# RMS row sums in the MLP and gate norms moved from a plain fp32 ones-matmul to a pair of f32r matmuls over split halves

A Trainium2 kernel in raw Bass, reviewed for correctness before it was run.

## The reference

~~~python
import math
import jax, jax.numpy as jnp
from jax import lax
import numpy as np
D_MODEL = 2048
BATCH = 1
SEQ = 256
DEPTH = 2
DEC_BATCH = 1
DEC_SEQ = 64
PAST_LEN = 512
CHUNK = 64
QBLOCK = 128
HEAD_DIM = 64
MIX_WIDTH = D_MODEL
GROUP_WIDTH = MIX_WIDTH // 4
A_HEADS = GROUP_WIDTH // HEAD_DIM
A_KV_HEADS = 2
A_WINDOW = 128
A_WIN_CHUNKS = A_WINDOW // CHUNK
B_HEADS = 4
B_QK_DIM = 64
B_V_DIM = GROUP_WIDTH // B_HEADS
C_HEADS = 8
C_Q_RANK = 384
C_KV_RANK = 128
C_NOPE = 64
C_ROPE = 32
C_V_DIM = GROUP_WIDTH // C_HEADS
ROPE_THETA = 10000.0
D_HEADS = 8
D_HEAD_DIM = GROUP_WIDTH // D_HEADS
D_FF = 4 * D_MODEL
PLE_DIM = 256
NORM_EPS = 1e-6
NEG = -1e30
IN_SPLITS = (A_HEADS * HEAD_DIM, A_KV_HEADS * HEAD_DIM, A_KV_HEADS * HEAD_DIM,
             B_HEADS * 2 * B_QK_DIM, B_HEADS * 2 * B_QK_DIM, B_HEADS * B_V_DIM,
             C_Q_RANK, C_KV_RANK, C_ROPE,
             D_HEADS * D_HEAD_DIM, D_HEADS * D_HEAD_DIM, D_HEADS * D_HEAD_DIM, D_HEADS)
IN_WIDTH = sum(IN_SPLITS)
kernel_name = 'hybrid_stream_encoder_step'
def rms_norm(x, g):
    xf = x.astype(jnp.float32)
    y = xf * lax.rsqrt(jnp.mean(xf * xf, axis=-1, keepdims=True) + NORM_EPS)
    return (y * g.astype(jnp.float32)).astype(x.dtype)
def alibi_slopes(n):
    return jnp.asarray(2.0 ** (-8.0 * np.arange(1, n + 1) / n), dtype=jnp.float32)
def apply_rope(x, pos):
    half = x.shape[-1] // 2
    inv = ROPE_THETA ** (-jnp.arange(half, dtype=jnp.float32) / half)
    ang = pos.astype(jnp.float32)[:, None] * inv
    ang = ang.reshape(ang.shape[0], *([1] * (x.ndim - 3)), half)
    cos, sin = jnp.cos(ang), jnp.sin(ang)
    x1 = x[..., :half].astype(jnp.float32)
    x2 = x[..., half:].astype(jnp.float32)
    return jnp.concatenate([x1 * cos - x2 * sin, x2 * cos + x1 * sin], axis=-1).astype(x.dtype)
def map_query_blocks(fn, *arrays):
    t = arrays[0].shape[1]
    if t <= QBLOCK or t % QBLOCK:
        return fn(*arrays)
    nb = t // QBLOCK
    def split(a):
        return jnp.moveaxis(a.reshape(a.shape[0], nb, QBLOCK, *a.shape[2:]), 1, 0)
    out = lax.map(lambda args: fn(*args), tuple(split(a) for a in arrays))
    out = jnp.moveaxis(out, 0, 1)
    return out.reshape(out.shape[0], t, *out.shape[3:])
def window_attention(q, k, v, qpos, kpos, sinks, slopes):
    b, n, tq, h, d = q.shape
    kvh = k.shape[3]
    r = h // kvh
    qg = q.reshape(b, n, tq, kvh, r, d)
    s = jnp.einsum('bnqgrd,bnkgd->bngrqk', qg, k, preferred_element_type=jnp.float32) * (1.0 / math.sqrt(d))
    qc = (qpos // CHUNK)[:, :, None]
    kc = (kpos // CHUNK)[:, None, :]
    valid = (kpos[:, None, :] >= 0) & (kc <= qc) & (kc >= qc - A_WIN_CHUNKS)
    dist = jnp.abs(qpos[:, :, None] - kpos[:, None, :]).astype(jnp.float32)
    bias = -slopes.reshape(kvh, r)[None, :, :, None, None] * dist[:, None, None]
    s = jnp.where(valid[:, None, None], s + bias, NEG)
    sink = sinks.astype(jnp.float32).reshape(kvh, r, 1, 1)
    m = jnp.maximum(s.max(axis=-1, keepdims=True), sink)
    p = jnp.exp(s - m)
    p = p / (p.sum(axis=-1, keepdims=True) + jnp.exp(sink - m))
    o = jnp.einsum('bngrqk,bnkgd->bnqgrd', p.astype(v.dtype), v)
    return o.reshape(b, n * tq, h * d)
def diff_attention(q, k, v, qpos, kpos, lam, slopes):
    d = q.shape[-1]
    def block(qb, qpb):
        qp = qpb[0]
        s = jnp.einsum('bqhcd,bkhcd->bhcqk', qb, k, preferred_element_type=jnp.float32) * (1.0 / math.sqrt(d))
        valid = (kpos[None, :] // CHUNK) <= (qp[:, None] // CHUNK)
        dist = jnp.abs(qp[:, None] - kpos[None, :]).astype(jnp.float32)
        s = jnp.where(valid, s - slopes[:, None, None, None] * dist, NEG)
        a = jax.nn.softmax(s, axis=-1)
        w = a[:, :, 0] - lam * a[:, :, 1]
        return jnp.einsum('bhqk,bkhe->bqhe', w.astype(v.dtype), v)
    return map_query_blocks(block, q, qpos)
def mla_attention(q_nope, q_rope, k_nope, k_rope, v, qpos, kpos):
    scale = 1.0 / math.sqrt(q_nope.shape[-1] + q_rope.shape[-1])
    def block(qn, qr, qpb):
        qp = qpb[0]
        s = (jnp.einsum('bqhd,bkhd->bhqk', qn, k_nope, preferred_element_type=jnp.float32)
             + jnp.einsum('bqhd,bkd->bhqk', qr, k_rope, preferred_element_type=jnp.float32)) * scale
        valid = (kpos[None, :] // CHUNK) <= (qp[:, None] // CHUNK)
        a = jax.nn.softmax(jnp.where(valid, s, NEG), axis=-1)
        return jnp.einsum('bhqk,bkhe->bqhe', a.astype(v.dtype), v)
    return map_query_blocks(block, q_nope, q_rope, qpos)
def forgetting_attention(q, k, v, fq, fk, qpos, kpos):
    d = q.shape[-1]
    fk_t = jnp.moveaxis(fk, 1, 2)[:, :, None, :]
    def block(qb, fqb, qpb):
        qp = qpb[0]
        s = jnp.einsum('bqhd,bkhd->bhqk', qb, k, preferred_element_type=jnp.float32) * (1.0 / math.sqrt(d))
        s = s + (jnp.moveaxis(fqb, 1, 2)[:, :, :, None] - fk_t)
        valid = kpos[None, :] <= qp[:, None]
        a = jax.nn.softmax(jnp.where(valid, s, NEG), axis=-1)
        return jnp.einsum('bhqk,bkhe->bqhe', a.astype(v.dtype), v)
    return map_query_blocks(block, q, fq, qpos)
def trunk_layer(x, ple, past, li,
                g_mix, w_in, a_gq, a_gk, a_sinks,
                b_gq, b_gk, b_lq1, b_lk1, b_lq2, b_lk2, b_gout,
                c_gcq, c_wq_up, c_gckv, c_wkv_up, c_gqn, c_gkn, c_gqr, c_gkr,
                d_gq, d_gk, d_bf, w_out, g_mlp, w_up, w_down, g_ple, w_ple, w_ple_gate):
    bsz, t, _ = x.shape
    p_len = 0 if past is None else past[2].shape[1]
    qpos = p_len + jnp.arange(t)
    kpos = jnp.arange(p_len + t)
    h = rms_norm(x, g_mix)
    offs = np.cumsum(IN_SPLITS)[:-1].tolist()
    (aq, ak, av, bq, bk, bv, ccq, cckv, ckr, dq, dk, dv, dfl) = jnp.split(h @ w_in, offs, axis=-1)
    def with_past(i, new):
        return new if past is None else jnp.concatenate([past[i].astype(new.dtype), new], axis=1)
    aq = rms_norm(aq.reshape(bsz, t, A_HEADS, HEAD_DIM), a_gq)
    ak = rms_norm(ak.reshape(bsz, t, A_KV_HEADS, HEAD_DIM), a_gk)
    av = av.reshape(bsz, t, A_KV_HEADS, HEAD_DIM)
    slopes_a = alibi_slopes(A_HEADS)
    if past is None:
        nc = t // CHUNK
        wc = A_WIN_CHUNKS
        def band(z):
            zc = z.reshape(bsz, nc, CHUNK, *z.shape[2:])
            zp = jnp.pad(zc, ((0, 0), (wc, 0)) + ((0, 0),) * (zc.ndim - 2))
            return jnp.concatenate([zp[:, j:j + nc] for j in range(wc + 1)], axis=2)
        qp_a = jnp.arange(nc)[:, None] * CHUNK + jnp.arange(CHUNK)[None]
        kp_a = (jnp.arange(nc)[:, None] - wc) * CHUNK + jnp.arange((wc + 1) * CHUNK)[None]
        oa = window_attention(aq.reshape(bsz, nc, CHUNK, A_HEADS, HEAD_DIM), band(ak), band(av),
                              qp_a, kp_a, a_sinks, slopes_a)
        keep = min(A_WINDOW, t)
        new_ak, new_av = ak[:, t - keep:], av[:, t - keep:]
    else:
        lc = past[0].shape[1]
        k_all = jnp.concatenate([past[0].astype(ak.dtype), ak], axis=1)
        v_all = jnp.concatenate([past[1].astype(av.dtype), av], axis=1)
        kp_a = jnp.concatenate([p_len - lc + jnp.arange(lc), qpos])[None]
        oa = window_attention(aq[:, None], k_all[:, None], v_all[:, None], qpos[None], kp_a, a_sinks, slopes_a)
        new_ak, new_av = k_all[:, -lc:], v_all[:, -lc:]
    bq = rms_norm(bq.reshape(bsz, t, B_HEADS, 2, B_QK_DIM), b_gq)
    bk = rms_norm(bk.reshape(bsz, t, B_HEADS, 2, B_QK_DIM), b_gk)
    bv = bv.reshape(bsz, t, B_HEADS, B_V_DIM)
    lam_init = 0.8 - 0.6 * math.exp(-0.3 * li)
    lam = (jnp.exp(jnp.sum(b_lq1.astype(jnp.float32) * b_lk1.astype(jnp.float32)))
           - jnp.exp(jnp.sum(b_lq2.astype(jnp.float32) * b_lk2.astype(jnp.float32))) + lam_init)
    ob = diff_attention(bq, with_past(2, bk), with_past(3, bv), qpos[None], kpos, lam, alibi_slopes(B_HEADS))
    ob = (rms_norm(ob, b_gout) * (1.0 - lam_init)).reshape(bsz, t, GROUP_WIDTH)
    cq = (rms_norm(ccq, c_gcq) @ c_wq_up).reshape(bsz, t, C_HEADS, C_NOPE + C_ROPE)
    q_nope = rms_norm(cq[..., :C_NOPE], c_gqn)
    q_rope = apply_rope(rms_norm(cq[..., C_NOPE:], c_gqr), qpos)
    ckv = rms_norm(cckv, c_gckv)
    kr = apply_rope(rms_norm(ckr, c_gkr), qpos)
    ckv_all = with_past(4, ckv)
    kr_all = with_past(5, kr)
    kv = (ckv_all @ c_wkv_up).reshape(bsz, p_len + t, C_HEADS, C_NOPE + C_V_DIM)
    k_nope = rms_norm(kv[..., :C_NOPE], c_gkn)
    oc = mla_attention(q_nope, q_rope, k_nope, kr_all, kv[..., C_NOPE:], qpos[None], kpos)
    oc = oc.reshape(bsz, t, GROUP_WIDTH)
    dq = rms_norm(dq.reshape(bsz, t, D_HEADS, D_HEAD_DIM), d_gq)
    dk = rms_norm(dk.reshape(bsz, t, D_HEADS, D_HEAD_DIM), d_gk)
    dv = dv.reshape(bsz, t, D_HEADS, D_HEAD_DIM)
    logf = jax.nn.log_sigmoid(dfl.astype(jnp.float32) + d_bf.astype(jnp.float32))
    logf_all = logf if past is None else jnp.concatenate([past[8].astype(jnp.float32), logf], axis=1)
    cum_f = jnp.cumsum(logf_all, axis=1)
    od = forgetting_attention(dq, with_past(6, dk), with_past(7, dv), cum_f[:, p_len:], cum_f, qpos[None], kpos)
    od = od.reshape(bsz, t, GROUP_WIDTH)
    x = x + jnp.concatenate([oa, ob, oc, od], axis=-1) @ w_out
    x = x + jnp.square(jax.nn.relu(rms_norm(x, g_mlp) @ w_up)) @ w_down
    x = x + (ple.astype(x.dtype) @ w_ple) * jax.nn.sigmoid(rms_norm(x, g_ple) @ w_ple_gate)
    return x, (new_ak, new_av, bk, bv, ckv, kr, dk, dv, logf)
def setup_inputs(seed: int = 0) -> dict:
    key = jax.random.key(seed)
    ks = iter(jax.random.split(key, 64))
    def nrm(shape, scale=1.0):
        return jax.random.normal(next(ks), shape, jnp.float32) * scale
    def gain(n):
        return 1.0 + 0.02 * nrm((DEPTH, n))
    a_buf = min(A_WINDOW, PAST_LEN)
    return {
        'x_prompt': nrm((BATCH, SEQ, D_MODEL)),
        'x_sample': nrm((DEC_BATCH, DEC_SEQ, D_MODEL)),
        'p_prompt': nrm((DEPTH, BATCH, SEQ, PLE_DIM)),
        'p_sample': nrm((DEPTH, DEC_BATCH, DEC_SEQ, PLE_DIM)),
        'cache_a_k': nrm((DEPTH, DEC_BATCH, a_buf, A_KV_HEADS, HEAD_DIM)),
        'cache_a_v': nrm((DEPTH, DEC_BATCH, a_buf, A_KV_HEADS, HEAD_DIM)),
        'cache_b_k': nrm((DEPTH, DEC_BATCH, PAST_LEN, B_HEADS, 2, B_QK_DIM)),
        'cache_b_v': nrm((DEPTH, DEC_BATCH, PAST_LEN, B_HEADS, B_V_DIM)),
        'cache_c_kv': nrm((DEPTH, DEC_BATCH, PAST_LEN, C_KV_RANK)),
        'cache_c_krope': nrm((DEPTH, DEC_BATCH, PAST_LEN, C_ROPE)),
        'cache_d_k': nrm((DEPTH, DEC_BATCH, PAST_LEN, D_HEADS, D_HEAD_DIM)),
        'cache_d_v': nrm((DEPTH, DEC_BATCH, PAST_LEN, D_HEADS, D_HEAD_DIM)),
        'cache_d_logf': jax.nn.log_sigmoid(nrm((DEPTH, DEC_BATCH, PAST_LEN, D_HEADS)) + 2.0),
        'g_mix': gain(D_MODEL),
        'w_in': nrm((DEPTH, D_MODEL, IN_WIDTH), D_MODEL ** -0.5),
        'a_gq': gain(HEAD_DIM),
        'a_gk': gain(HEAD_DIM),
        'a_sinks': nrm((DEPTH, A_HEADS), 0.5),
        'b_gq': gain(B_QK_DIM),
        'b_gk': gain(B_QK_DIM),
        'b_lq1': nrm((DEPTH, B_QK_DIM), 0.1),
        'b_lk1': nrm((DEPTH, B_QK_DIM), 0.1),
        'b_lq2': nrm((DEPTH, B_QK_DIM), 0.1),
        'b_lk2': nrm((DEPTH, B_QK_DIM), 0.1),
        'b_gout': gain(B_V_DIM),
        'c_gcq': gain(C_Q_RANK),
        'c_wq_up': nrm((DEPTH, C_Q_RANK, C_HEADS * (C_NOPE + C_ROPE)), C_Q_RANK ** -0.5),
        'c_gckv': gain(C_KV_RANK),
        'c_wkv_up': nrm((DEPTH, C_KV_RANK, C_HEADS * (C_NOPE + C_V_DIM)), C_KV_RANK ** -0.5),
        'c_gqn': gain(C_NOPE),
        'c_gkn': gain(C_NOPE),
        'c_gqr': gain(C_ROPE),
        'c_gkr': gain(C_ROPE),
        'd_gq': gain(D_HEAD_DIM),
        'd_gk': gain(D_HEAD_DIM),
        'd_bf': 2.0 + 0.1 * nrm((DEPTH, D_HEADS)),
        'w_out': nrm((DEPTH, MIX_WIDTH, D_MODEL), MIX_WIDTH ** -0.5),
        'g_mlp': gain(D_MODEL),
        'w_up': nrm((DEPTH, D_MODEL, D_FF), D_MODEL ** -0.5),
        'w_down': nrm((DEPTH, D_FF, D_MODEL), 0.7 * D_FF ** -0.5),
        'g_ple': gain(D_MODEL),
        'w_ple': nrm((DEPTH, PLE_DIM, D_MODEL), PLE_DIM ** -0.5),
        'w_ple_gate': nrm((DEPTH, D_MODEL, D_MODEL), D_MODEL ** -0.5),
    }
def reference(x_prompt, x_sample, p_prompt, p_sample,
              cache_a_k, cache_a_v, cache_b_k, cache_b_v, cache_c_kv, cache_c_krope,
              cache_d_k, cache_d_v, cache_d_logf,
              g_mix, w_in, a_gq, a_gk, a_sinks,
              b_gq, b_gk, b_lq1, b_lk1, b_lq2, b_lk2, b_gout,
              c_gcq, c_wq_up, c_gckv, c_wkv_up, c_gqn, c_gkn, c_gqr, c_gkr,
              d_gq, d_gk, d_bf, w_out, g_mlp, w_up, w_down, g_ple, w_ple, w_ple_gate):
    weights = (g_mix, w_in, a_gq, a_gk, a_sinks,
               b_gq, b_gk, b_lq1, b_lk1, b_lq2, b_lk2, b_gout,
               c_gcq, c_wq_up, c_gckv, c_wkv_up, c_gqn, c_gkn, c_gqr, c_gkr,
               d_gq, d_gk, d_bf, w_out, g_mlp, w_up, w_down, g_ple, w_ple, w_ple_gate)
    caches = (cache_a_k, cache_a_v, cache_b_k, cache_b_v, cache_c_kv, cache_c_krope,
              cache_d_k, cache_d_v, cache_d_logf)
    yp, ys = x_prompt, x_sample
    st_p = [[] for _ in caches]
    st_s = [[] for _ in caches]
    for li in range(DEPTH):
        lw = [w[li] for w in weights]
        yp, new_p = trunk_layer(yp, p_prompt[li], None, li, *lw)
        ys, new_s = trunk_layer(ys, p_sample[li], tuple(c[li] for c in caches), li, *lw)
        for lst, s in zip(st_p, new_p):
            lst.append(s)
        for lst, s in zip(st_s, new_s):
            lst.append(s)
    (a_k_p, a_v_p, b_k_p, b_v_p, c_kv_p, c_krope_p, d_k_p, d_v_p, d_logf_p) = [jnp.stack(l) for l in st_p]
    (a_k_s, a_v_s, b_k_s, b_v_s, c_kv_s, c_krope_s, d_k_s, d_v_s, d_logf_s) = [jnp.stack(l) for l in st_s]
    return (yp, ys,
            a_k_p, a_v_p, b_k_p, b_v_p, c_kv_p, c_krope_p, d_k_p, d_v_p, d_logf_p,
            a_k_s, a_v_s, b_k_s, b_v_s, c_kv_s, c_krope_s, d_k_s, d_v_s, d_logf_s)
_drawn_inputs = setup_inputs
def setup_inputs(seed=0):
    import zlib
    import numpy as np
    out = dict(_drawn_inputs(seed))
    spreads = {}
    factors = {'cache_c_krope': 2.976,
     'cache_d_logf': 46.521,
     'a_gq': 8.0,
     'a_gk': 2.739,
     'a_sinks': 64.0,
     'b_gq': 7.662,
     'b_gk': 2.847,
     'b_lq1': 3.93,
     'b_gout': 6.09,
     'c_gcq': 8.0,
     'c_gckv': 2.794,
     'c_gqn': 8.0,
     'c_gkn': 8.0,
     'c_gqr': 8.0,
     'c_gkr': 2.929,
     'd_gq': 8.0,
     'd_gk': 2.948,
     'g_mlp': 3.199,
     'g_ple': 200.0}
    for name, (base, spread) in spreads.items():
        noise = np.random.default_rng([zlib.crc32(name.encode()), seed]).standard_normal(out[name].shape)
        drawn = base * np.exp(spread * noise) if base else spread * noise
        out[name] = __import__('jax').numpy.asarray(drawn.astype(out[name].dtype))
    for name, factor in factors.items():
        out[name] = (out[name] * factor).astype(out[name].dtype)
    return out
~~~

## The kernel before

This version passed the check below.

Parts that the change does not touch are left out, as marked.

~~~python
import concourse.bass as bass
from concourse import mybir
from contextlib import ExitStack
DM, SEQ, DSEQ, PAST, DEPTH = 2048, 256, 64, 512, 2
TOK = SEQ + DSEQ
CHUNK, WINDOW = 64, 128
HD = 64
ROPE, CQR, CKVR = 32, 384, 128
FF, PLE = 8192, 256
EPS = 1e-6
NEG = -1e30
KB = DM // 128
UK = 2
XW = 256 + 128
RING = 4
FG = FF // DM
W_A, W_B, W_C, W_D = 0, 768, 2304, 2848
CEXT, DEXT = HD + ROPE, HD + 2
KEYS = PAST + DSEQ
ALLK = KEYS + SEQ
T_ID, T_TRI, T_NDA, T_NDB, T_MC, T_MD, T_NDS, T_COS, T_SIN, T_END = (
    0, 128, 256, 512, 768, 896, 1024, 1600, 1648, 1696)
VECS = [("a_gq", HD), ("a_gk", HD), ("b_gq", HD), ("b_gk", HD), ("d_gq", HD), ("d_gk", HD), ("c_gcq", CQR),
# ... lines 24 to 29 left out
VW = _n
GROUPS = "AABBCCDD"
MAPS = 4
def items_of(group):
    return [((0, 1), 0, 128), ((2, 3), 128, 128)] if group == "B" else [((m,), m * HD, HD) for m in range(MAPS)]
ITEMS = [(j, maps, col, w) for j, g in enumerate(GROUPS) for maps, col, w in items_of(g)]
N_ITEMS = len(ITEMS)
N_MAPS = MAPS * len(GROUPS)
def build(nc, I, O):
    f32 = mybir.dt.float32
    ALU, ACT, AX = mybir.AluOpType, mybir.ActivationFunctionType, mybir.AxisListType
    X = AX.X
    ctx = ExitStack()
    with ctx:
        f32r = mybir.dt.float32r
        top = [nc.sbuf_base + (-nc.sbuf_base) % 64]
        def sb(name, shape, dtype=f32, at=None):
            words = 1
            for n in shape[1:]:
                words *= n
            if at is None:
                at = top[0]
                top[0] += 4 * (words + (-words) % 8)
            return nc.alloc_sbuf_tensor_at(name, shape, dtype, offset=at)
        def sem(name):
            return ctx.enter_context(nc.semaphore(name))
        at = top[0]
        x = sb("x", [128, KB, TOK])
        proj_b = sb("proj_b", [128, 3, 1536], at=at)
        early = top[0]
        hid = sb("hid", [128, KB, TOK])
        hhi = sb("hhi", [128, KB, TOK], f32r, early)
        early += 4 * KB * TOK // 2
# ... lines 63 to 71 left out
        kcache = sb("kcache", [128, 4, 256])
        wlo = sb("wlo", [128, RING, 1024], f32r, top[0] - 4 * RING * 1024)
        at = top[0]
        kT = sb("kT", [128, MAPS, ALLK])
        qT = sb("qT", [128, MAPS, TOK])
        vtok = sb("vtok", [128, 7, 256])
        prob = sb("prob", [128, 4, 960])
        probT = sb("probT", [128, 704])
        xhi = sb("xhi", [128, KB, TOK], f32r, at)
        xlo = sb("xlo", [128, KB, TOK], f32r, at + 4 * KB * TOK + 64)
        assert at + 8 * KB * TOK + 64 <= top[0]
        at = top[0]
        ring = sb("ring", [128, RING, 1024])
        rlo = sb("rlo", [128, RING, 1024], f32r, at)
        at = top[0]
        whi = sb("whi", [128, RING, 1024], f32r)
        ahead = sb("ahead", [128, 3072], at=at)
        table = sb("table", [128, T_END])
        vec = sb("vec", [128, VW])
        gains = sb("gains", [128, 3, KB])
        ones = sb("ones", [128, 128])
        eps = sb("eps", [128, 1])
        at = top[0]
        arena = sb("arena", [128, KB * TOK])
        hlo = sb("hlo", [128, KB, TOK], f32r, at)
        proj_d = arena[:, 0:3 * 1544].rearrange("p (t n) -> p t n", t=3)
        plout = arena[:, :].rearrange("p (b n) -> p b n", b=KB)
        otok = sb("otok", [128, 3, 256])
        otmp = sb("otmp", [128, 3, 256])
        flog = sb("flog", [128, 7, 8])
        fcum = sb("fcum", [128, 7, 8])
        fsm = sb("fsm", [128, 8, 24])
        mx = sb("mx", [128, N_MAPS, 3])
        sums = sb("sums", [128, N_MAPS, 3])
        sm = sb("sm", [128, N_MAPS, 3])
        es = sb("es", [128, 8, 3])
        rinv = sb("rinv", [128, N_MAPS, 3])
        ssq = sb("ssq", [128, 64])
        root = sb("root", [128, 64])
        rstd = sb("rstd", [128, 64])
        lam = sb("lam", [128, 8])
        rtok = sb("rtok", [128, 3])
        rroot = sb("rroot", [128, TOK])
        rfeat = sb("rfeat", [128, TOK])
        acc = sb("acc", [128, TOK + 64])
        at = top[0]
        proj_ac = sb("proj_ac", [128, 3, 768], at=at)
        hlast = sb("hlast", [128, 4, TOK], f32r, at)
        t0 = sb("t0", [128, 2, TOK])
        t1 = sb("t1", [128, 2, TOK])
        pleh = sb("pleh", [128, 2, TOK], f32r)
        plel = sb("plel", [128, 2, TOK], f32r)
        cqT_pad = cqT[:, 3 * TOK:]
        xsave = nc.dram_tensor("xsave", (128, KB, TOK), f32).ap()
        assert top[0] <= nc.sbuf_usable_end
        sq = prob[:, :, :].rearrange("p a b -> p (a b)")
        ps = ctx.enter_context(nc.psum_tensor("ps", [128, 8, 512], f32))
        psf = ps[:, :, :].rearrange("p b n -> p (b n)")
        ident = table[:, T_ID:T_ID + 128]
        tri = table[:, T_TRI:T_TRI + 128]
        cos = table[:, T_COS:T_COS + 48].rearrange("p (t n) -> p t n", t=3)
        sin = table[:, T_SIN:T_SIN + 48].rearrange("p (t n) -> p t n", t=3)
        def proj(g):
            return proj_ac if g in "AC" else proj_b if g == "B" else proj_d
        def v(name):
            w = dict(VECS)[name]
            return vec[:, VOFF[name]:VOFF[name] + w]
        raw_loaded = [sem(f"raw_loaded{i}") for i in range(RING)]
        unit_used = sem("unit_used")
        bank_full = sem("bank_full")
        half_free = sem("half_free")
        wout_full = sem("wout_full")
# ... lines 144 to 152 left out
        lo_ready = sem("lo_ready")
        acc_ready = sem("acc_ready")
        rms_summed = sem("rms_summed")
        rms_ready = sem("rms_ready")
        inv_ready = sem("inv_ready")
# ... lines 158 to 214 left out
        TAIL = UNITS - TAIL0
        MLP0 = TAIL0 + 8
        Q_MLP, Q_PLE = MLP0 // RING, MLP0 // RING + 16 * FG
        SLOT = UNITS // RING
        CHUNKS = 44
        N_RMS = 3
        SLOPE_A = [2.0 ** -(h + 1) for h in range(8)]
        SLOPE_B = [2.0 ** -(2 * (h + 1)) for h in range(4)]
        WIN = {"A": [(0, 8, 2, 512, 0), (1, 4, 4, 256, 512)],
# ... lines 224 to 226 left out
        CHUNK_AT = {c[0]: c for cs in WIN.values() for c in cs}
        GROUP_OF = {c[0]: g for g, cs in WIN.items() for c in cs}
        N_WIN = len(CHUNK_AT)
        DONE_A, DONE_B, DONE_D, DONE_C = 2, 5, 9, 11
        FILL = {0: {"prep": 10, "copied": 1, "T0": 6, "T1": 7, "T2": 10, "V2": 1, "T3": 9, "V3": 1, "out": 3},
# ... lines 232 to 234 left out
        OUT_K = [(0, 8), (8, 12)]
        OUT_PARTS = (4, 2)
        OUT_UNIT = (1, 2)
        LAT_AT = {(4, "lat"): 0, (4, "T0"): 1}
        OUT_FILL = {4: {"norm": 8, "lat": 16, "T0": 2, "T1": 3, "T2": 3, "T3": 2, "V3": 2, "out": 2},
# ... lines 240 to 244 left out
        AT, OUT_AT = {}, {}
        STREAM = [(no, u) for no, u, t in pieces("A") if t == 0]
        N_UP = len(STREAM)
        N_WU = sum(c[1] for c in CHUNK_AT.values())
# ... lines 249 to 267 left out
        POS = {unit: i for i, unit in enumerate(STREAM)}
        LEAD = 3
        HALVES = {place: [POS[no, u] + LEAD for no, u, t in todo if t == 2 and POS[no, u] + LEAD < N_WU]
                  for place, todo in AT.items()}
        HL = N_WU + TAIL
        LO_COLS = 256
        N_STORED = {"A": 6, "B": 4, "C": 4, "D": 6}
# ... lines 275 to 283 left out
        KEYS_AT = {j: USED[j - 1, "PREP"] + RING if j else RING for j in range(len(GROUPS))}
        VALUES_AT = {j: USED[j - 1, "PV"] + RING if j else RING for j in range(len(GROUPS))}
        STORE_AT = {g: USED[j, "PREP"] + RING for g, j in (("A", 0), ("B", 2), ("C", 4), ("D", 6))}
        SAVE_AT = N_UP
        BACK_AT = USED[3, "OT"] + RING
        assert max(KEYS_AT.values()) < TAIL0 + RING and max(VALUES_AT.values()) < TAIL0 + RING
        JOB_END = [1 + max(i for i, it in enumerate(ITEMS) if it[0] == j) for j in range(len(GROUPS))]
# ... lines 291 to 294 left out
        NORM = {n: i for i, n in enumerate(["A", "B", "O2", "O3", "C", "L4", "L5", "D"])}
        N_NORM = len(NORM)
        PREP = {}
# ... lines 298 to 302 left out
        ORDER = [0, 1, 2, 3, "lat", 4, 5, 6, 7]
# ... lines 304 to 308 left out
        PREP_TOT = tuple(_t)
        N_PREP = sum(_t)
        KEXTENT = {"A": HD, "B": HD, "C": CEXT, "D": DEXT}
# ... lines 312 to 324 left out
        CUM = ps[:, 0, 0:56]
# ... lines 326 to 365 left out
        def _(sp):
            def hold(s, value):
                sp.wait_ge(s, value)
                sp.sem_inc(sp_passed, 1)
            def load(l, q4, u, dst_cols, src, tail=False):
                s = u % RING
                if tail:
# ... lines 373 to 474 left out
            for tile in range(2):
                sp.dma_start(hid[:, :, :].rearrange("p a b -> p (a b)")[:, tile * DM:(tile + 1) * DM],
                             I["x_prompt"][0, tile * 128:(tile + 1) * 128, :]).then_inc(x_loaded, 16)
            sp.dma_start(arena[0:DSEQ, 0:DM], I["x_sample"][0, :, :]).then_inc(x_loaded, 16)
            with sp.Fori(0, DEPTH) as l:
# ... lines 480 to 515 left out
                for c in range(4):
                    load(l, Q_PLE, c, 1024, I["w_ple"][l, :, 512 * c:512 * (c + 1)].rearrange("(a p) n -> p a n", p=128),
                         True)
                with sp.Fori(0, 4) as c:
                    chunk(l, Q_PLE + 1 + 2 * c, I["w_ple_gate"], 0, 512 * c, 512, 2)
            for tile in range(2):
                sp.wait_ge(y_copied, 4 * (tile + 1))
                sp.dma_start(O["y_prompt"][0, tile * 128:(tile + 1) * 128, :],
                             hid[:, :, :].rearrange("p a b -> p (a b)")[:, tile * DM:(tile + 1) * DM]).then_inc(x_loaded, 16)
            sp.wait_ge(y_copied, 12)
            sp.dma_start(O["y_sample"][0, :, :], arena[0:DSEQ, 0:DM]).then_inc(x_loaded, 16)
# ... lines 527 to 530 left out
        def _(pool):
# ... lines 532 to 534 left out
            pool.dma_start(table[:, :], I["table"]).then_inc(table_loaded, 16)
            for t, val in ((ones[:, :], 1.0), (eps[:, :], EPS), (proj_ac[:, :, :], 0.0), (mx[:, :, :], 0.0), (flog[:, :, :], 0.0)):
                nc.gpsimd.memset(t, val)
            nc.gpsimd.memset(sums[:, :, :], 1.0).then_inc(cleared, 1)
            with pool.Fori(0, DEPTH) as l:
                def lower_in_place(n, cols):
                    s = n % RING
                    hold(hi_ready, l * HL + n + 1)
                    for c in range(0, cols, LO_COLS):
                        w = min(LO_COLS, cols - c)
                        last = nc.gpsimd.tensor_tensor(rlo[:, s, c:c + w], ring[:, s, c:c + w],
                                                       whi[:, s, c:c + w].bitcast(f32), ALU.subtract)
                    last.then_inc(lo_ready, 1)
                for n in range(N_WU):
# ... lines 549 to 552 left out
                def lower_half(u4, s):
                    hold(hi_ready, l * HL + N_WU + RING * u4 + s + 1)
                    for c in range(0, 1024, LO_COLS):
                        last = nc.gpsimd.tensor_tensor(wlo[:, s, c:c + LO_COLS], ring[:, s, c:c + LO_COLS],
                                                       whi[:, s, c:c + LO_COLS].bitcast(f32), ALU.subtract)
                    last.then_inc(lo_ready, 1)
                hold(ext_ready, 4 * l + 4)
# ... lines 560 to 562 left out
        N_VEC = len(VECS) + 2
        KC = [1, 2, 3, 4, 6, 6, 7, 8]
        VC = [1, 2, 3, 4, 4, 4, 5, 6]
        @block.tensor
        def _(pe):
            mm = nc.tensor.matmul
            def hold(s, value):
                pe.wait_ge(s, value)
# ... lines 571 to 577 left out
            def product(out, w, k, m, x2, start, stop):
                (hi, lo), (xh, xl), cols = w, x2, slice(m * 128, (m + 1) * 128)
                mm(out, lo[:, k, cols], xh, start=start, stop=False)
                mm(out, hi[:, k, cols], xl, start=False, stop=False)
                return mm(out, hi[:, k, cols], xh, start=False, stop=stop)
            def gemm_chunk(l, q4, half, chunk_no, src, before_unit=None, before_last=None, units=KB // UK, first=0):
                nk = UK
                hold(half_free, l * CHUNKS + chunk_no + 1)
                for u in range(units):
# ... lines 587 to 589 left out
                    for m in range(4):
                        if m == 3 and u == 0 and before_last:
                            before_last()
                        for k in range(nk):
                            last = product(ps[:, 4 * half + m, 0:TOK], w, k, m, src(u * nk + k),
                                           u == 0 and k == 0, u == units - 1 and k == nk - 1)
                        if u == units - 1 and m < 3:
                            last.then_inc(bank_full, 1)
                    last.then_inc(unit_used, 1)
            def x_block(k):
                return xhi[:, k, :], xlo[:, k, :]
            def last_block(k):
                return hhi[:, OUT_K[1][1] + k, :], hlast[:, k, :]
            def hid_block(k):
                return hhi[:, k, :], hlo[:, k, :]
            def transpose_embeddings(l):
                hold(ple_loaded, 32 * (l + 1))
                hold(half_free, l * CHUNKS + 4)
                for fb in range(2):
                    for t, o, n in ((0, 0, 128), (1, 128, 128), (2, 256, DSEQ)):
                        last = tr(ps[:, 4 + fb, o:o + n], otmp[0:n, t, fb * 128:(fb + 1) * 128])
                last.then_inc(pleT_full, 1)
            def rms_feature(l, p, half):
                hold(acc_ready, l * 3 + p + 1)
                mm(ps[:, 4 * half + 3, 0:TOK], ones[:, :], acc[:, 0:TOK], start=True, stop=True).then_inc(rms_summed, 1)
            def w_in_piece(l, no, u, t):
                _, units, nk, ncol, _ = CHUNK_AT[no]
                n = POS[no, u]
                if u == 0 and no > 1:
                    hold(proj_copied, 3 * (l * N_WIN + (0 if no == 2 else no - 1)) + t + 1)
                if t == 0:
                    hold(lo_ready, l * HL + n + 1)
                    if no == 0:
                        hold(xsplit, l * KB + min(KB, (u + 1) * nk))
                hi, lo = (w[:, n % RING, 0:nk * ncol].rearrange("p (a n) -> p a n", a=nk) for w in (whi, rlo))
                out = ps[:, chunk_bank(no) + t, 0:ncol]
                for k in range(nk):
                    kk = u * nk + k
                    head = xw[:, kk, t * 128:(t + 1) * 128]
                    mm(out, head, lo[:, k, :], start=(kk == 0), stop=False)
                    if t < 2:
                        mm(out, xv[:, kk, t * 128:(t + 1) * 128], hi[:, k, :], start=False, stop=False)
                    last = mm(out, head, hi[:, k, :], start=False, stop=(kk == KB - 1))
                if t == 2:
                    last.then_inc(unit_used, 1)
                elif u == units - 1:
                    last.then_inc(proj_full, 1)
            def w_out_block(l, r, b, part):
# ... lines 638 to 644 left out
                per_unit = OUT_UNIT[r]
                at = POS[f"out{r}", b // per_unit]
                if b % per_unit == 0 and part == 0:
                    unit(l, at)
                w = ring[:, at % RING, :].rearrange("p (a n) -> p a n", a=k1 - k0)
                c = b % per_unit * 128
                for k in range(k0 + 2 * part, k0 + 2 * part + 2):
                    last = mm(ps[:, out_bank(r * KB + b), 0:TOK], w[:, k - k0, c:c + 128], hid[:, k, :], start=(k == k0), stop=(k == k1 - 1))
                if part == OUT_PARTS[r] - 1:
                    last.then_inc(unit_used if b % per_unit == per_unit - 1 else wout_full, 1)
# ... lines 655 to 683 left out
            def latents(l, hh):
# ... lines 685 to 692 left out
                for t in range(3):
                    for k in range(3):
                        last = mm(ps[:, first + t, 0:MAPS * CEXT], cqT[:, k * TOK + t * 128:k * TOK + t * 128 + 128],
                                  w[k], start=(k == 0), stop=(k == 2))
                    if t < 2:
# ... lines 698 to 701 left out
                for i in range(7):
# ... lines 703 to 710 left out
                    else:
# ... lines 712 to 715 left out
                        if i == 6:
                            hold(lat_copied[1], l * 12 + 4)
                    last = mm(ps[:, lat_bank(hh, i), :], ckvT[:, off:off + 128], wk, start=True, stop=True)
                    if i < 6:
                        last.then_inc(lat_full, 1)
# ... lines 721 to 724 left out
            def cumulate(l):
                hold(flog_ready, l + 1)
                hold(fc_loaded, 16 * (l + 1))
                for tiles in ([0, 1, 2, 3, 4], [5, 6]):
                    for n, t in enumerate(tiles):
                        rows = DSEQ if t == 4 else 128
                        for e in tiles[:n]:
                            mm(CUM[:, t * 8:(t + 1) * 8], ones[:, :], flog[:, e, :], start=(e == tiles[0]), stop=False)
                        last = mm(CUM[:, t * 8:(t + 1) * 8], tri[0:rows, :], flog[0:rows, t, :], start=(n == 0), stop=True)
                last.then_inc(fcum_full, 1)
            def score_map(l, q):
# ... lines 736 to 743 left out
                qs = qT[0:K, m, 256:TOK]
                mm(S[0:DSEQ, 0:n0], qs, kk[:, k0:k0 + n0], start=True, stop=True)
                if ns > 512:
                    mm(S[0:DSEQ, 512:ns], qs, kk[:, k0 + 512:k0 + ns], start=True, stop=True)
                mm(S[:, 576:704], qT[0:K, m, 0:128], kk[:, KEYS:KEYS + 128], start=True, stop=True)
                mm(S[:, 704:960], qT[0:K, m, 128:256], kk[:, KEYS:KEYS + 256], start=True, stop=True)\
                    .then_inc(scores_ready, 1)
            def transpose_probs(l, it):
# ... lines 752 to 761 left out
                P = prob[:, q % 4, :]
# ... lines 763 to 770 left out
            def weigh_values(l, it):
# ... lines 772 to 776 left out
                for i in range(nb):
                    mm(ps[0:DSEQ, 4, 0:w], probT[:, 384 + i * 64:384 + (i + 1) * 64], values(j, col, w, 4 - nb + i),
                       start=(i == 0), stop=False)
                mm(ps[0:DSEQ, 4, 0:w], probT[0:DSEQ, 384 + nb * 64:384 + (nb + 1) * 64],
                   values(j, col, w, 4)[0:DSEQ, :], start=False, stop=True)
                mm(ps[:, 4, w:2 * w], probT[:, 0:128], values(j, col, w, 5), start=True, stop=True)
                mm(ps[:, 4, 2 * w:3 * w], probT[:, 128:256], values(j, col, w, 5), start=True, stop=False)
                mm(ps[:, 4, 2 * w:3 * w], probT[:, 256:384], values(j, col, w, 6), start=False, stop=True)\
                    .then_inc(out_ready, 1)
            def attention(l, j):
# ... lines 787 to 827 left out
            hold(x_copied, 1)
            hflat = hid[:, :, :].rearrange("p a b -> p (a b)")
            for k in range(KB):
                if k >= 8:
# ... lines 832 to 836 left out
            with pe.Fori(0, DEPTH) as l:
                hold(half_free, l * CHUNKS + 2)
                for no, u, t in pieces("A"):
                    w_in_piece(l, no, u, t)
                    if (no, u, t) == (0, 7, 2):
                        hold(acc_ready, l * 3 + 1)
                        for tile in range(3):
                            last = mm(ps[:, 3, tile:tile + 1], acc[:, tile * 128:(tile + 1) * 128], ones[:, 0:1],
                                      start=True, stop=True)
                        last.then_inc(rms_summed, 1)
                for j, g in enumerate(GROUPS):
                    if j == 4:
# ... lines 849 to 931 left out
        def prep_target(j, what, m, b):
# ... lines 933 to 938 left out
            K = KEXTENT[GROUPS[j]]
# ... lines 940 to 948 left out
        def _(act):
            A = nc.scalar.activation
# ... lines 951 to 976 left out
            def rms_root(l, n, src, dst):
                act.wait_ge(rms_summed, l * N_RMS + n + 1)
                A(dst, src, ACT.Sqrt, bias=eps[:, 0:1], scale=1.0 / DM).then_inc(rms_ready, 1)
            def norm_squares(name):
# ... lines 981 to 1079 left out
            with act.Fori(0, DEPTH) as l:
# ... lines 1081 to 1110 left out
                for c in range(4):
# ... lines 1112 to 1114 left out
                    if c < 3:
                        A(hid[:, 4 * c:4 * c + 4, :], x[:, 4 * c:4 * c + 4, :], ACT.Square).then_inc(mlp_squares, 1)
                A(hid[:, 12:16, :], x[:, 12:16, :], ACT.Square).then_inc(mlp_squares, 1)
                with act.Fori(1, 3) as i:
                    upper_halves(l, Q_MLP + i)
# ... lines 1120 to 1123 left out
                for s in range(RING):
                    x_uppers(2, 4 * s)
                    upper_halves(l, Q_PLE + 1, (s,))
                    A(hid[:, 4 * s:4 * s + 4, :], x[:, 4 * s:4 * s + 4, :], ACT.Square).then_inc(gate_squares, 1)
                for i in range(2, 9):
                    upper_halves(l, Q_PLE + i)
# ... lines 1130 to 1136 left out
        def _(dve):
            V = nc.vector
            STEPS = 1024
# ... lines 1140 to 1149 left out
            def first_split(l):
                dve.wait_ge(mix_loaded, 16 * (l + 1))
                for b in range(KB):
# ... lines 1153 to 1156 left out
                    V.scalar_tensor_tensor(out=xw[:, b, TOK:XW], in0=x[:, b, 256:TOK], scalar=g, in1=head[:, 256:TOK],
                                           op0=ALU.mult, op1=ALU.subtract).then_inc(xsplit, 1)
            def split_heads(l, j):
                for fb in range(2):
                    dve.wait_ge(hid_copied, l * 16 + 2 * j + fb + 1)
                    V.tensor_tensor(hlast[:, 2 * (j - 6) + fb, :], ps[:, 4 - fb, 0:TOK], hhi[:, 2 * j + fb, :].bitcast(f32),
                                    ALU.subtract).then_inc(split_ready, 1)
            def add_blocks(sq16):
                return V.tensor_reduce(acc[:, 0:TOK], sq16.rearrange("p b n -> p n b"), X, ALU.add)
            def first_squares(l):
                dve.wait_ge(first_squared, (l + 1) * 4)
                done(add_blocks(plout[:, :, :]))
                V.tensor_copy(acc[:, TOK:], acc[:, 256:TOK]).then_inc(acc_ready, 1)
            def split_blocks(l, p, b0, b1):
                for b in range(b0, b1):
                    dve.wait_ge(x_upper, l * 2 * KB + KB * (p - 1) + b + 1)
                    V.scalar_tensor_tensor(out=xlo[:, b, :], in0=x[:, b, :], scalar=gains[:, p, b:b + 1],
                                           in1=xhi[:, b, :].bitcast(f32), op0=ALU.mult, op1=ALU.subtract).then_inc(split_ready, 1)
            def copy_chunk(l, no):
                _, units, nk, ncol, c0 = CHUNK_AT[no]
# ... lines 1177 to 1230 left out
            def rope(x1, x2, c, s, a, b):
# ... lines 1232 to 1234 left out
                done(mul(x2, x2, c))
                V.tensor_tensor(x1, x1, a, ALU.subtract)
                return add(x2, x2, b)
            def latent_copies(l, hh):
# ... lines 1239 to 1277 left out
            def forget_log_input(l):
                z, az, e, u, d, ln, r = forget_rows()
                dve.wait_ge(fz_act, 2 * l + 1)
                done(V.tensor_scalar(u, e, 1.0, None, ALU.add))
                V.tensor_scalar(d, u, 1.0, 1e-30, ALU.subtract, ALU.add).then_inc(fz_ready, 1)
            def forget_log(l):
                z, az, e, u, d, ln, r = forget_rows()
# ... lines 1285 to 1290 left out
                for o, i, n in ((5, 0, 2), (4, 2, 1)):
                    last = V.scalar_tensor_tensor(out=flog[:, o:o + n, :], in0=zt[:, i:i + n, :], scalar=0.0,
                                                  in1=rt[:, i:i + n, :], op0=ALU.min, op1=ALU.subtract)
                last.then_inc(flog_ready, 1)
            def forget_keys(l, j):
                hh = j % 2
                K, Q = kext_of("D"), qext_of("D")
# ... lines 1298 to 1342 left out
            def bias_and_max(l, j, maps):
                g, hh = GROUPS[j], j % 2
                for m in maps:
# ... lines 1346 to 1364 left out
                    if g == "A":
                        sink = v("a_sinks")[:, q:q + 1].broadcast_to([128, 3])
                        done(V.tensor_tensor(mx[:, q, :], mx[:, q, :], sink, ALU.max))
                        V.tensor_tensor(es[:, q, :], sink, mx[:, q, :], ALU.subtract).then_inc(sink_ready, 1)
                    V.tensor_scalar(sm[:, q, :], mx[:, q, :], -scale_of(g), None, ALU.mult).then_inc(shift_ready, 1)
            def attention(l, j):
# ... lines 1371 to 1376 left out
                for i, it in enumerate(its):
# ... lines 1378 to 1387 left out
                    if g == "B":
# ... lines 1389 to 1394 left out
                        for t, (lo, hi, n) in enumerate(spans):
                            last = V.scalar_tensor_tensor(out=P0[0:n, lo:hi], in0=P0[0:n, lo:hi], scalar=rinv[0:n, q, t:t + 1],
                                                          in1=P1[0:n, lo:hi], op0=ALU.mult, op1=ALU.subtract)
                        last.then_inc(mix_ready, 1)
                    dve.wait_ge(probsT_ready, l * N_ITEMS + it + 1)
# ... lines 1400 to 1419 left out
                if g == "B":
                    norm(l, f"O{j}")
                    gain(otok[:, :, :].rearrange("p t (h d) -> p t h d", d=128), v("b_gout"), 3, 2, 128).then_inc(job_out, 1)
                else:
                    V.tensor_copy(otmp[:, 0, 1:2], otok[:, 0, 0:1]).then_inc(job_out, 1)
                filled(l, j, "out")
            def block_done(l, n0, no, m, units=8):
                if m < 3:
                    dve.wait_ge(bank_full, l * 3 * CHUNKS + 3 * no + m + 1)
                else:
                    dve.wait_ge(unit_used, l * UNITS + n0 + units + RING)
            def add_chunk(l, n0, no, half, blk, units=8):
                for m in range(4):
                    block_done(l, n0, no, m, units)
                    d = x[:, blk + m, :] if isinstance(blk, int) else x[:, bass.ds(blk + m, 1), :]
                    s = ps[:, 4 * half + m, 0:TOK] if isinstance(blk, int) else ps[:, 4 * half + m:4 * half + m + 1, 0:TOK]
                    last = add(d, s, d)
                last.then_inc(half_free, 1)
            V.memset(ps[:, :, :], 0.0).then_inc(x_copied, 1)
            dve.sem_inc(job_out, 1)
            dve.wait_ge(cleared, 1)
            for k in range(KB):
                dve.wait_ge(x_full, k + 1)
                last = V.tensor_copy(x[:, k, :], ps[:, k % 8, 0:TOK])
                if k < KB - 1:
                    last.then_inc(x_copied, 1)
            last.then_inc(half_free, 2)
            dve.wait_ge(half_free, 2)
            with dve.Fori(0, DEPTH) as l:
                here[0] = l * STEPS
                count[0] = 0
                first_split(l)
                first_squares(l)
                copy_chunk(l, 0)
                copy_chunk(l, 1)
                dve.wait_ge(vec_loaded, 16 * N_VEC * (l + 1))
                V.tensor_scalar(v("a_sinks"), v("a_sinks"), HD ** 0.5, None, ALU.mult)
                V.tensor_scalar(v("b_gout"), v("b_gout"), vec[:, VOFF["lam_init"] + 1:VOFF["lam_init"] + 2], None, ALU.mult)
                mul(otmp[:, 0, 0:HD], v("b_lq1"), v("b_lk1"))
                done(mul(otmp[:, 0, HD:2 * HD], v("b_lq2"), v("b_lk2")))
                V.tensor_reduce(lam[:, 0:2], otmp[:, 0, 0:2 * HD].rearrange("p (a d) -> p a d", a=2), X, ALU.add)\
                    .then_inc(lam_in, 1)
                norm(l, "A")
                gain(heads("A", 0, 512), v("a_gq"), 3, 8, HD)
                gain(heads("A", 512, 640), v("a_gk"), 3, 2, HD).then_inc(group_ready, 1)
                for j, g in enumerate(GROUPS):
                    if j == 2:
                        dve.wait_ge(lam_exp, l + 1)
                        done(V.tensor_tensor(lam[:, 4:5], lam[:, 2:3], lam[:, 3:4], ALU.subtract))
                        done(add(lam[:, 5:6], lam[:, 4:5], vec[:, VOFF["lam_init"]:VOFF["lam_init"] + 1]))
                        norm(l, "B")
# ... lines 1471 to 1491 left out
                        forget_keys(l, 6)
                        filled(l, j, "norm")
                    if j == 7:
                        dve.wait_ge(stored["C"], 16 * N_STORED["C"] * (l + 1))
                        split_heads(l, 6)
                    prep(l, j)
                    filled(l, j, "prep")
                    attention(l, j)
                assert count[0] < STEPS - 40
                split_heads(l, 7)
                dve.wait_ge(stored["D"], 16 * N_STORED["D"] * (l + 1))
                for c in range(4):
                    if c == 2:
                        dve.wait_ge(pleT_full, l + 1)
                        done(V.tensor_copy(pleh[:, :, :], ps[:, 4:6, 0:TOK]))
                        V.tensor_tensor(plel[:, :, :], ps[:, 4:6, 0:TOK], pleh[:, :, :].bitcast(f32), ALU.subtract)\
                            .then_inc(pleT_copied, 1)
                    add_chunk(l, TAIL0 + 2 * c, c, c % 2, 4 * c, units=2)
                    dve.wait_ge(half_free, l * CHUNKS + 2 + c + 1)
                    split_blocks(l, 1, 4 * c, 4 * c + 4)
                dve.wait_ge(mlp_squares, (l + 1) * 4)
                add_blocks(hid[:, :, :]).then_inc(acc_ready, 1)
                dve.wait_ge(rms_ready, l * N_RMS + 2)
                V.reciprocal(rfeat[:, :], rroot[:, :]).then_inc(inv_ready, 1)
                dve.wait_ge(inv_ready, l * 2 + 1)
                for g in range(FG):
                    for c in range(4):
                        for m in range(4):
                            block_done(l, MLP0 + 64 * g + 8 * c, 4 + 8 * g + c, m)
                            ins = V.scalar_tensor_tensor(out=t0[:, m % 2, :], in0=ps[:, 4 * (c % 2) + m, 0:TOK], scalar=0.0,
                                                         in1=rfeat[:, :], op0=ALU.max, op1=ALU.mult)
                            if m < 3:
                                done(ins)
                            else:
                                ins.then_inc(half_free, 1)
                                dve.wait_ge(half_free, l * CHUNKS + 2 + 4 + 8 * g + c + 1)
                            mul(hhi[:, 4 * c + m, :], t0[:, m % 2, :], t0[:, m % 2, :])
                            done(mul(t1[:, m % 2, :], t0[:, m % 2, :], t0[:, m % 2, :]))
                            V.tensor_tensor(hlo[:, 4 * c + m, :], t1[:, m % 2, :], hhi[:, 4 * c + m, :].bitcast(f32),
                                            ALU.subtract).then_inc(hid_ready, 1)
                    for c in range(4):
                        add_chunk(l, MLP0 + 32 + 64 * g + 8 * c, 8 + 8 * g + c, c % 2, 4 * c)
                gain_blocks = 0
                for c in range(4):
                    for m in range(4):
                        block_done(l, MLP0 + 256 + c, 36 + c, m, 1)
                        last = V.tensor_copy(plout[:, 4 * c + m, :], ps[:, 4 * (c % 2) + m, 0:TOK])
                    last.then_inc(half_free, 1)
                    if c == 0:
                        dve.wait_ge(half_free, l * CHUNKS + 2 + 4 + 8 * FG)
                    if c:
                        n = 2 if c < 3 else KB - 4
                        split_blocks(l, 2, gain_blocks, gain_blocks + n)
                        gain_blocks += n
                dve.wait_ge(gate_squares, (l + 1) * 4)
                add_blocks(hid[:, :, :]).then_inc(acc_ready, 1)
                dve.wait_ge(rms_ready, l * N_RMS + N_RMS)
                V.reciprocal(rfeat[:, :], rroot[:, :]).then_inc(inv_ready, 1)
                dve.wait_ge(inv_ready, (l + 1) * 2)
                def finish(b):
                    dve.wait_ge(sig_ready, l * 16 + b + 1)
                    done(mul(plout[:, b, :], t1[:, b % 2, :], plout[:, b, :]))
                    last = add(x[:, b, :], x[:, b, :], plout[:, b, :])
                    if b % 4 == 3:
                        last.then_inc(half_free, 1)
                for b in range(KB):
                    c, m = b // 4, b % 4
                    if b and m == 0:
                        finish(b - 1)
                    block_done(l, MLP0 + 260 + 8 * c, 40 + c, m)
                    mul(t0[:, b % 2, :], ps[:, 4 * (c % 2) + m, 0:TOK], rfeat[:, :]).then_inc(sig_in, 1)
                    if m:
                        finish(b - 1)
                finish(KB - 1)
                V.memset(lam[:, 7:8], 0.0).then_inc(step, STEPS - count[0])
                dve.wait_ge(half_free, (l + 1) * CHUNKS + 2)
            hflat = hid[:, :, :].rearrange("p a b -> p (a b)")
            for i in range(12):
                t, q = i // 4, i % 4
# ... lines 1571 to 1574 left out
OUTS = [("y_prompt", (1, SEQ, DM)), ("y_sample", (1, DSEQ, DM)),
# ... lines 1576 to 1583 left out
def constants():
# ... lines 1585 to 1597 left out
    t[:, T_NDS:T_NDS + KEYS] = -np.abs(PAST + p[:, None] - np.arange(KEYS)[None, :])
    half = ROPE // 2
    inv = np.float32(10000.0) ** (-np.arange(half, dtype=np.float32) / np.float32(half))
    for tile, first in enumerate((0, 128, PAST)):
        ang = ((first + p).astype(np.float32)[:, None] * inv).astype(np.float32)
# ... lines 1603 to 1606 left out
def kernel(**inputs):
    import numpy as np
    import concourse.bacc as bacc
    from concourse.bass_utils import run_bass_kernel_spmd
    nc = bacc.Bacc("TRN2", target_bir_lowering=False, num_devices=1)
    arrays, I, O = {}, {}, {}
    for name, a in {**inputs, **constants()}.items():
        a = np.ascontiguousarray(a)
        arrays[f"in_{name}"] = a
        I[name] = nc.dram_tensor(f"in_{name}", a.shape, mybir.dt.from_np(a.dtype), kind="ExternalInput").ap()
    for name, shape in OUTS:
        O[name] = nc.dram_tensor(f"out_{name}", shape, mybir.dt.float32, kind="ExternalOutput").ap()
# ... lines 1619 to 1622 left out
~~~

## The change

The cross-partition sum behind the MLP and gate RMS norms was one fp32 matmul of `ones` against `acc`. The change splits `acc` on the Vector engine into an f32r upper half and an f32r remainder. Two accumulating f32r matmuls against an f32r copy of the ones matrix then sum them, so the tensor engine avoids the slower fp32 path at close to fp32 precision. The halves share the bytes of `t0`, which is idle at both points.

~~~diff
--- before.py
+++ after.py
@@ -89,8 +89,9 @@
         table = sb("table", [128, T_END])
         vec = sb("vec", [128, VW])
         gains = sb("gains", [128, 3, KB])
         ones = sb("ones", [128, 128])
+        ones_r = sb("ones_r", [128, 128], f32r)
         eps = sb("eps", [128, 1])
         at = top[0]
         arena = sb("arena", [128, KB * TOK])
         hlo = sb("hlo", [128, KB, TOK], f32r, at)
@@ -118,8 +119,9 @@
         proj_ac = sb("proj_ac", [128, 3, 768], at=at)
         hlast = sb("hlast", [128, 4, TOK], f32r, at)
         t0 = sb("t0", [128, 2, TOK])
         t1 = sb("t1", [128, 2, TOK])
+        acc_halves = sb("acc_halves", [128, 2, TOK], f32r, at)
         pleh = sb("pleh", [128, 2, TOK], f32r)
         plel = sb("plel", [128, 2, TOK], f32r)
         cqT_pad = cqT[:, 3 * TOK:]
         xsave = nc.dram_tensor("xsave", (128, KB, TOK), f32).ap()
@@ -610,9 +612,10 @@
                         last = tr(ps[:, 4 + fb, o:o + n], otmp[0:n, t, fb * 128:(fb + 1) * 128])
                 last.then_inc(pleT_full, 1)
             def rms_feature(l, p, half):
                 hold(acc_ready, l * 3 + p + 1)
-                mm(ps[:, 4 * half + 3, 0:TOK], ones[:, :], acc[:, 0:TOK], start=True, stop=True).then_inc(rms_summed, 1)
+                mm(ps[:, 4 * half + 3, 0:TOK], ones_r[:, :], acc_halves[:, 1, :], start=True, stop=False)
+                mm(ps[:, 4 * half + 3, 0:TOK], ones_r[:, :], acc_halves[:, 0, :], start=False, stop=True).then_inc(rms_summed, 1)
             def w_in_piece(l, no, u, t):
                 _, units, nk, ncol, _ = CHUNK_AT[no]
                 n = POS[no, u]
                 if u == 0 and no > 1:
@@ -1437,8 +1440,9 @@
                 last.then_inc(half_free, 1)
             V.memset(ps[:, :, :], 0.0).then_inc(x_copied, 1)
             dve.sem_inc(job_out, 1)
             dve.wait_ge(cleared, 1)
+            V.tensor_copy(ones_r[:, :], ones[:, :])
             for k in range(KB):
                 dve.wait_ge(x_full, k + 1)
                 last = V.tensor_copy(x[:, k, :], ps[:, k % 8, 0:TOK])
                 if k < KB - 1:
@@ -1509,9 +1513,12 @@
                     add_chunk(l, TAIL0 + 2 * c, c, c % 2, 4 * c, units=2)
                     dve.wait_ge(half_free, l * CHUNKS + 2 + c + 1)
                     split_blocks(l, 1, 4 * c, 4 * c + 4)
                 dve.wait_ge(mlp_squares, (l + 1) * 4)
-                add_blocks(hid[:, :, :]).then_inc(acc_ready, 1)
+                done(add_blocks(hid[:, :, :]))
+                done(V.tensor_copy(acc_halves[:, 0, :], acc[:, 0:TOK]))
+                V.tensor_tensor(acc_halves[:, 1, :], acc[:, 0:TOK], acc_halves[:, 0, :].bitcast(f32), ALU.subtract)\
+                    .then_inc(acc_ready, 1)
                 dve.wait_ge(rms_ready, l * N_RMS + 2)
                 V.reciprocal(rfeat[:, :], rroot[:, :]).then_inc(inv_ready, 1)
                 dve.wait_ge(inv_ready, l * 2 + 1)
                 for g in range(FG):
@@ -1543,9 +1550,12 @@
                         n = 2 if c < 3 else KB - 4
                         split_blocks(l, 2, gain_blocks, gain_blocks + n)
                         gain_blocks += n
                 dve.wait_ge(gate_squares, (l + 1) * 4)
-                add_blocks(hid[:, :, :]).then_inc(acc_ready, 1)
+                done(add_blocks(hid[:, :, :]))
+                done(V.tensor_copy(acc_halves[:, 0, :], acc[:, 0:TOK]))
+                V.tensor_tensor(acc_halves[:, 1, :], acc[:, 0:TOK], acc_halves[:, 0, :].bitcast(f32), ALU.subtract)\
+                    .then_inc(acc_ready, 1)
                 dve.wait_ge(rms_ready, l * N_RMS + N_RMS)
                 V.reciprocal(rfeat[:, :], rroot[:, :]).then_inc(inv_ready, 1)
                 dve.wait_ge(inv_ready, (l + 1) * 2)
                 def finish(b):
~~~

## The check

The check is the build for the chip, then a run in the instruction-level simulator with its race detector on. The run must end, and the outputs must be finite and agree with the reference within bounds. The ways it can end:

A. it passes
B. a data race: two accesses to the same memory (SBUF, PSUM or DRAM) that nothing orders, a PSUM bank conflict among them
C. a semaphore race: a wait that different increments can meet, or an increment or clear that is not ordered with a wait and can change what the wait sees
D. deadlock or hang: instructions wait on each other for ever, whether the build finds the cycle, the simulator stops, or the run times out
E. NaN or inf turns up in an output or on the way
F. wrong values: finite, but they differ from the reference by more than the check allows
G. a read of memory that was never written or still holds another tile's data, or an access out of bounds
H. the build refuses the kernel: no space, an operand or instruction that the hardware rules do not allow, or a check of the builder such as low-precision accumulation
I. the chip stops the program with an error

## The review, before the run

**`acc_halves` placement.** It sits at `at`, where `proj_ac`, `hlast` and `t0` also start. The two overlays do not advance `top[0]`, so `t0` begins at `at` as well. `acc_halves` is 2·320 = 640 words, exactly `t0` and exactly `hlast` blocks 0–1. `pleh` starts 1280 words in and is untouched.

**First write (MLP norm), earlier users of the bytes.**
- The tensor engine reads `hlast` in the four tail chunks. Before the new write, `add_chunk` for c = 3 has passed `dve.wait_ge(unit_used, l * UNITS + n0 + units + RING)`. That increment comes from the last matmul of the last tail unit, so all `hlast` reads are over.
- Stores of the C projection from `proj_ac` were waited for through `stored["C"]` before `split_heads(l, 6)` wrote this region.

**Second write (gate norm).** The last users are the MLP multiplications on the Vector engine, closed by `done(mul(t1..., t0..., t0...))`. The previous layer's ScalarE reads of `t0` are closed by `sig_ready` in `finish`.

**Next writer after each read.** `t0` is next written after `dve.wait_ge(rms_ready, ...)`. ScalarE raises `rms_ready` only after `rms_summed`, which the second matmul increments. Matmuls complete in program order, so both reads are finished.

**Chain on the Vector engine.** Each is closed by `done(...)`. The subtraction carries `acc_ready`, which covers both halves.

**`ones_r`.** Pool sets `ones` before the memset that raises `cleared`. The Vector engine waits for `cleared` before `V.tensor_copy(ones_r[:, :], ones[:, :])`. The copy has no increment of its own, but the tensor engine first reads it after an `acc_ready` from a much later Vector instruction. Nothing rewrites it.

**Counts.**
- `acc_ready` still rises three times a layer: `first_squares`, MLP and gate. `hold(acc_ready, l * 3 + p + 1)` with p = 1, 2 still matches.
- `rms_summed` stays at one per norm, since only the second matmul increments.
- `x_copied` is unaffected by the new startup copy.
- `step` gains four `done` calls a layer. The closing `STEPS - count[0]` absorbs them if the total stays below 1024. The assertion before the tail does not bound that total: the visible tail adds about 129 (112 MLP, 16 `finish`, 1 `pleh`), beyond the 40 reserved. The earlier version passed, so only a count within four of the limit would break.

**`acc` itself.** The first norm still reads `acc` and `ones` as fp32 in the `w_in` pass. The later norms now read `acc` only on the Vector engine, so its rewrites have fewer foreign readers than before.

**PSUM.** Both matmuls target bank `4 * half + 3`, columns 0–319. The first has `start=True`, the second `start=False, stop=True`. Nothing comes between them in that bank, and the bank's ordering against chunk block m = 3 is unchanged.

**Operand rules.** Both operands are f32r and written by instructions with f32r outputs. The copy, subtract and `.bitcast(f32)` pattern is the one used for `pleh`/`plel`. Shapes are [128,128] by [128,320], within one bank. All 128 partitions and all columns are written.

**Numerics.** Ones are exact in f32r. The remainder keeps the bits that the upper half drops, so the sum stays near fp32 accuracy. The gate's factor of 200 scales a small relative error in the norm, and the GEMMs it feeds already use the same kind of split.

**Least trusted place.** `ones_r` is a new 512-byte allocation per partition, checked by `assert top[0] <= nc.sbuf_usable_end`. The visible tensors, with `vec` estimated at about 1490 words, come to roughly 180 KB. The Trainium skill's SBUF page gives about 208 KiB usable. The omitted allocations must hold `xw`, `xv`, `cqT` and others, partly overlaid. The `xsave` round trip suggests that space is tight. An overflow cannot be excluded, but 128 words is small.

Chances: A 87%, B 3%, C 1%, D 1%, E 1%, F 2%, G 1%, H 4%, I 0%.

Forecast: A

## The result

The version passed the check. It also gave the right result on a Trainium2 chip.

## Which parts matter

Each of these was run through the same check:

- the change without its part at lines 614 to 614 (from `mm(ps[:, 4 * half + 3, 0:TOK], ones[:, :], acc[:, 0:TOK], start=True, `) of the kernel before: passed the check
- the change without its part at lines 1513 to 1513 (from `add_blocks(hid[:, :, :]).then_inc(acc_ready, 1)`) of the kernel before: read memory that it had not written, or went out of bounds ("RuntimeError: Attempt to read data for sbuf tensor acc_halves_103 (id: 60) accessed memory that's potentially conflicting with /   - hlast_100 (line 53, ")
- the change without its part at lines 1547 to 1547 (from `add_blocks(hid[:, :, :]).then_inc(acc_ready, 1)`) of the kernel before: read memory that it had not written, or went out of bounds ("RuntimeError: Attempt to read data for sbuf tensor acc_halves_103 (id: 60) accessed memory that's potentially conflicting with /   - t0_101 (line 53, ")

## Why

It holds because the waits between engines that the earlier version already had also cover the new accesses, because the new `done(...)` calls order the chain on the Vector engine, and because the bytes that the two new matmuls read are written first: the halves just before each norm, `ones_r` once at the start.

**Shared bytes.** `acc_halves` starts at the same `at` as `hlast` and `t0`, and its 640 words cover `t0` exactly. Two runs with a part left out confirm who owned the bytes last.
- Without the MLP-norm writes, the simulator refused the read and named `hlast_100`.
- Without the gate-norm writes, it refused again and named `t0_101`.

So each norm needs its own writes. Halves left from the MLP norm cannot serve the gate norm, since `t0` has taken the bytes in between. Both messages are cut off, so other names may follow.

**Writes against earlier readers.** Before the MLP write, the last `add_chunk` waits for `l * UNITS + n0 + units + RING`. With `n0 = TAIL0 + 6` and `units = 2`, that covers all eight tail units, whose last matmul increments `unit_used`. Reads of `hlast` are then over. Before the gate write, the MLP's uses of `t0` are on the Vector engine, and each multiplication that closes them carries `done(...)`.

**Reads against the next writer.** The Vector engine writes `t0` again only after `rms_ready`. ScalarE raises that after `rms_summed`, which the second matmul increments. Putting the increment on the first matmul would have let ScalarE take the root before the second matmul had added the upper half (not run).

**The Vector chain.** The sum feeds the copy and the subtraction, and the copy feeds the subtraction, so the two `done(...)` calls close these same-engine dependences. Of the three, only the subtraction raises `acc_ready`. Raising it at the sum would let the tensor engine read halves still being written (not run). The count stays at three per layer, so `hold(acc_ready, l * 3 + p + 1)` needs no change.

**The ones matrix.** `dve.wait_ge(cleared, 1)` precedes the copy into `ones_r`, and the first `acc_ready` that releases a read of it comes much later in Vector order. Dropping the copy would leave `ones_r` unwritten (not run).

**Accumulation and numbers.** The first matmul has `start=True`, the second `start=False`, in one bank with nothing between them in `rms_feature`. Ones are exact, and the subtraction recovers what the rounding to f32r dropped, itself written as f32r. On a chip, a second `start=True` would lose the remainder (not run).

**The matmul itself.** The change without the new matmul pair also passed: the fp32 matmul still found a valid sum in `acc`. The pair is therefore a different way to form the sum, not a repair.

The evidence does not settle the margin in the error bounds, the free space left in SBUF, how near `count[0]` comes to `STEPS`, or whether the pair is faster. No run separates the `ones_r` allocation or its copy.

## On a chip

A simulator pass alone leaves open how the hardware rounds f32r; here the chip run also gave the right result. The Trainium skill's page on VectorE perf modes reports stale same-engine reads without a semaphore, and the `done(...)` calls are the code's waits against that in the new chain; the body of `done` is among the lines left out. Nothing shown gives the chip's margin or its timing.

## The review in hindsight

The forecast was right. The deciding step was "The subtraction carries `acc_ready`, which covers both halves", together with the list of who held the shared bytes before each write. That list named `hlast` before the MLP norm and `t0` before the gate norm, and the two refused runs name the same tensors.

The doubt went mainly to SBUF space and to the `step` budget. Both depended on lines left out above, and the pass closes them for this build without showing how much room remains. No real flaw stands out.

## What to carry to other kernels

When a scratch tensor is laid over bytes with other owners, list the previous and next owner at each use, and check that every use rewrites the scratch first. Here two runs failed because one use had lost its own writes. When one producer becomes a chain, put the ready increment on its last instruction and, off the tensor engine, cover each same-engine dependence with a wait or an explicit drain. When one consuming matmul becomes two, put the release increment on the later one, since matmuls complete in program order; consumers on different engines each need an ordering of their own unless a chain of waits links them.
